# Expert phase: a half tile allowed in expert 0's first group, and each group's half tile transposed and split inside its own first chunk

A Trainium2 kernel in raw Bass, reviewed for correctness before it was run.

## The reference

~~~python
import jax, jax.numpy as jnp
from jax import lax
import numpy as np
D_MODEL = 1024
BATCH = 1
SEQ = 2048
DEPTH = 1
MIX_WIDTH = D_MODEL
GLA_HEADS = 4
GLA_DV = (MIX_WIDTH // 2) // GLA_HEADS
GLA_DK = GLA_DV // 2
GLA_GATE_RANK = 16
GLA_GATE_NORM = 16.0
GLA_CHUNK = 16
RET_HEADS = 4
RET_DK = (MIX_WIDTH // 2) // RET_HEADS
RET_DV = RET_DK
RET_CHUNK = 128
ROPE_BASE = 10000.0
N_EXPERTS = 32
TOP_K = 4
D_EXPERT = D_MODEL
SWIGLU_LIMIT = 7.0
SWIGLU_ALPHA = 1.702
EPS = 1e-6
GLA_QK = GLA_HEADS * GLA_DK
GLA_VW = GLA_HEADS * GLA_DV
RET_QK = RET_HEADS * RET_DK
RET_VW = RET_HEADS * RET_DV
MIX_IN = 2 * GLA_QK + 2 * GLA_VW + GLA_GATE_RANK + 2 * RET_QK + 2 * RET_VW
kernel_name = 'hymba_gla_retnet_moe_adaln'
def rmsnorm(x, w):
    xf = x.astype(jnp.float32)
    y = xf * lax.rsqrt(jnp.mean(xf * xf, axis=-1, keepdims=True) + EPS)
    return (y * w.astype(jnp.float32)).astype(x.dtype)
def layernorm_nobias(x, w):
    xf = x.astype(jnp.float32)
    mu = jnp.mean(xf, axis=-1, keepdims=True)
    var = jnp.mean(jnp.square(xf - mu), axis=-1, keepdims=True)
    return ((xf - mu) * lax.rsqrt(var + EPS) * w.astype(jnp.float32))
def rotary(x, positions):
    half = x.shape[-1] // 2
    inv = ROPE_BASE ** (-jnp.arange(half, dtype=jnp.float32) / half)
    ang = positions.astype(jnp.float32)[..., None] * inv
    cos = jnp.cos(ang)[:, :, None, :]
    sin = jnp.sin(ang)[:, :, None, :]
    x1, x2 = x[..., :half].astype(jnp.float32), x[..., half:].astype(jnp.float32)
    return jnp.concatenate([x1 * cos - x2 * sin, x1 * sin + x2 * cos], axis=-1).astype(x.dtype)
def chunk_state_scan(decay, U):
    def step(S, inp):
        d, u = inp
        return d * S + u, S
    _, prev = lax.scan(step, jnp.zeros_like(U[0]), (decay, U))
    return prev
def gla_chunked(q, k, v, log_a):
    B, S, H, dk = q.shape
    dv = v.shape[-1]
    C = GLA_CHUNK
    N = S // C
    q = q.reshape(B, N, C, H, dk)
    k = k.reshape(B, N, C, H, dk)
    v = v.reshape(B, N, C, H, dv)
    b = jnp.cumsum(log_a.astype(jnp.float32).reshape(B, N, C, H, dk), axis=2)
    causal = jnp.tril(jnp.ones((C, C), dtype=bool))[:, :, None, None]
    diff = b[:, :, :, None] - b[:, :, None, :]
    decay = jnp.exp(jnp.where(causal, diff, -jnp.inf))
    A = jnp.einsum('bntshd,bnshd->bnhts', decay * q[:, :, :, None], k)
    o_intra = jnp.einsum('bnhts,bnshv->bnthv', A, v)
    b_last = b[:, :, -1]
    k_up = k * jnp.exp(b_last[:, :, None] - b)
    U = jnp.einsum('bnshd,bnshv->nbhdv', k_up, v).astype(jnp.float32)
    chunk_decay = jnp.exp(b_last).transpose(1, 0, 2, 3)[..., None]
    S_prev = chunk_state_scan(chunk_decay, U)
    o_inter = jnp.einsum('bnthd,nbhdv->bnthv', q * jnp.exp(b), S_prev)
    return (o_intra + o_inter).reshape(B, S, H, dv)
def retention_chunked(q, k, v, log_gamma):
    B, S, H, dk = q.shape
    dv = v.shape[-1]
    C = RET_CHUNK
    N = S // C
    q = q.reshape(B, N, C, H, dk)
    k = k.reshape(B, N, C, H, dk)
    v = v.reshape(B, N, C, H, dv)
    idx = jnp.arange(C, dtype=jnp.float32)
    rel = idx[:, None] - idx[None, :]
    Dmask = jnp.where((rel >= 0)[None], jnp.exp(rel[None] * log_gamma[:, None, None]), 0.0)
    scores = jnp.einsum('bnthd,bnshd->bnhts', q, k) * Dmask
    o_intra = jnp.einsum('bnhts,bnshv->bnthv', scores, v)
    xi = jnp.exp((idx + 1.0)[:, None] * log_gamma[None, :])
    zeta = jnp.exp((C - 1.0 - idx)[:, None] * log_gamma[None, :])
    U = jnp.einsum('bnshd,bnshv->nbhdv', k * zeta[None, None, :, :, None], v).astype(jnp.float32)
    chunk_decay = jnp.broadcast_to(jnp.exp(C * log_gamma)[None, None, :, None, None], (N, 1, H, 1, 1))
    R_prev = chunk_state_scan(chunk_decay, U)
    o_inter = jnp.einsum('bnthd,nbhdv->bnthv', q * xi[None, None, :, :, None], R_prev)
    return (o_intra + o_inter).reshape(B, S, H, dv)
def hybrid_mixer(h, positions, w_in, w_gk2, b_gk, gla_onorm, ret_onorm, w_out):
    B, S, _ = h.shape
    sizes = [GLA_QK, GLA_QK, GLA_VW, GLA_VW, GLA_GATE_RANK, RET_QK, RET_QK, RET_VW, RET_VW]
    cuts = np.cumsum(sizes)[:-1].tolist()
    proj = h @ w_in
    gq, gk, gv, gg, glr, rq, rk, rv, rg = jnp.split(proj, cuts, axis=-1)
    gq = gq.reshape(B, S, GLA_HEADS, GLA_DK) * (GLA_DK ** -0.5)
    gk = gk.reshape(B, S, GLA_HEADS, GLA_DK)
    gv = gv.reshape(B, S, GLA_HEADS, GLA_DV)
    log_a = jax.nn.log_sigmoid((glr @ w_gk2 + b_gk).astype(jnp.float32)) / GLA_GATE_NORM
    log_a = log_a.reshape(B, S, GLA_HEADS, GLA_DK)
    o_gla = gla_chunked(gq, gk, gv, log_a)
    o_gla = rmsnorm(o_gla.astype(jnp.float32), gla_onorm) * jax.nn.silu(gg.reshape(B, S, GLA_HEADS, GLA_DV).astype(jnp.float32))
    log_gamma = jnp.log(1.0 - jnp.exp2(-5.0 - jnp.arange(RET_HEADS, dtype=jnp.float32)))
    rq = rotary(rq.reshape(B, S, RET_HEADS, RET_DK), positions)
    rk = rotary(rk.reshape(B, S, RET_HEADS, RET_DK), positions) * (RET_DK ** -0.5)
    rv = rv.reshape(B, S, RET_HEADS, RET_DV)
    o_ret = retention_chunked(rq, rk, rv, log_gamma)
    o_ret = layernorm_nobias(o_ret, ret_onorm) * jax.nn.silu(rg.reshape(B, S, RET_HEADS, RET_DV).astype(jnp.float32))
    o = jnp.concatenate([o_gla.reshape(B, S, GLA_VW), o_ret.reshape(B, S, RET_VW)], axis=-1).astype(h.dtype)
    return o @ w_out
def moe_ffn(h, w_router, b_router, w_gu, b_gu, w_down, b_down):
    B, S, D = h.shape
    T = B * S
    hf = h.reshape(T, D)
    logits = (hf @ w_router + b_router).astype(jnp.float32)
    top_val, top_idx = lax.top_k(logits, TOP_K)
    weights = jax.nn.softmax(top_val, axis=-1).astype(h.dtype)
    flat_e = top_idx.reshape(-1)
    order = jnp.argsort(flat_e)
    sorted_e = flat_e[order]
    tok = order // TOP_K
    group_sizes = jnp.bincount(flat_e, length=N_EXPERTS).astype(jnp.int32)
    xs = hf[tok]
    gu = lax.ragged_dot(xs, w_gu, group_sizes) + b_gu[sorted_e]
    gate, up = jnp.split(gu, 2, axis=-1)
    gate = jnp.minimum(gate, SWIGLU_LIMIT)
    up = jnp.clip(up, -SWIGLU_LIMIT, SWIGLU_LIMIT)
    act = (up + 1.0) * (gate * jax.nn.sigmoid(SWIGLU_ALPHA * gate))
    out = lax.ragged_dot(act.astype(h.dtype), w_down, group_sizes) + b_down[sorted_e]
    out = out * weights.reshape(-1)[order][:, None]
    y = jnp.zeros((T, D), dtype=out.dtype).at[tok].add(out)
    return y.reshape(B, S, D).astype(h.dtype)
def setup_inputs(seed: int = 0) -> dict:
    key = jax.random.key(seed)
    ks = jax.random.split(key, 24)
    f32 = jnp.float32
    L, D, E, F = DEPTH, D_MODEL, N_EXPERTS, D_EXPERT
    nrm = lambda k, shape, fan: jax.random.normal(k, shape, f32) * (fan ** -0.5)
    x = jax.random.normal(ks[0], (BATCH, SEQ, D), f32)
    c = jax.random.normal(ks[1], (BATCH, D), f32)
    positions = (jnp.arange(SEQ, dtype=jnp.int32)[None, :]
                 + jax.random.randint(ks[2], (BATCH, 1), 0, 1024, dtype=jnp.int32))
    return {
        'x': x,
        'c': c,
        'positions': positions,
        'w_ada': nrm(ks[3], (L, D, 6 * D), D),
        'b_ada': 0.02 * jax.random.normal(ks[4], (L, 6 * D), f32),
        'norm1': 1.0 + 0.05 * jax.random.normal(ks[5], (L, D), f32),
        'w_in': nrm(ks[6], (L, D, MIX_IN), D),
        'w_gk2': nrm(ks[7], (L, GLA_GATE_RANK, GLA_QK), GLA_GATE_RANK),
        'b_gk': 0.1 * jax.random.normal(ks[8], (L, GLA_QK), f32),
        'gla_onorm': 1.0 + 0.05 * jax.random.normal(ks[9], (L, GLA_DV), f32),
        'ret_onorm': 1.0 + 0.05 * jax.random.normal(ks[10], (L, RET_DV), f32),
        'w_out': nrm(ks[11], (L, MIX_WIDTH, D), MIX_WIDTH),
        'norm2': 1.0 + 0.05 * jax.random.normal(ks[12], (L, D), f32),
        'w_router': nrm(ks[13], (L, D, E), D),
        'b_router': 0.01 * jax.random.normal(ks[14], (L, E), f32),
        'w_gu': nrm(ks[15], (L, E, D, 2 * F), D),
        'b_gu': 0.02 * jax.random.normal(ks[16], (L, E, 2 * F), f32),
        'w_down': nrm(ks[17], (L, E, F, D), F),
        'b_down': 0.02 * jax.random.normal(ks[18], (L, E, D), f32),
        'norm_f': 1.0 + 0.05 * jax.random.normal(ks[19], (D,), f32),
    }
def reference(x, c, positions, w_ada, b_ada, norm1, w_in, w_gk2, b_gk, gla_onorm, ret_onorm,
              w_out, norm2, w_router, b_router, w_gu, b_gu, w_down, b_down, norm_f):
    for l in range(DEPTH):
        mod = jax.nn.silu(c) @ w_ada[l] + b_ada[l]
        sh1, sc1, g1, sh2, sc2, g2 = jnp.split(mod[:, None, :], 6, axis=-1)
        h = rmsnorm(x, norm1[l]) * (1.0 + sc1) + sh1
        x = x + g1 * hybrid_mixer(h, positions, w_in[l], w_gk2[l], b_gk[l],
                                  gla_onorm[l], ret_onorm[l], w_out[l])
        h = rmsnorm(x, norm2[l]) * (1.0 + sc2) + sh2
        x = x + g2 * moe_ffn(h, w_router[l], b_router[l], w_gu[l], b_gu[l], w_down[l], b_down[l])
    return rmsnorm(x, norm_f)
_drawn_inputs = setup_inputs
def setup_inputs(seed=0):
    import zlib
    import numpy as np
    out = dict(_drawn_inputs(seed))
    spreads = {}
    factors = {'b_router': 2.673, 'b_gu': 6.905, 'b_down': 8.0}
    for name, (base, spread) in spreads.items():
        noise = np.random.default_rng([zlib.crc32(name.encode()), seed]).standard_normal(out[name].shape)
        drawn = base * np.exp(spread * noise) if base else spread * noise
        out[name] = __import__('jax').numpy.asarray(drawn.astype(out[name].dtype))
    for name, factor in factors.items():
        out[name] = (out[name] * factor).astype(out[name].dtype)
    return out
~~~

## The kernel before

This version passed the check below.

Parts that the change does not touch are left out, as marked.

~~~python
from contextlib import ExitStack
import numpy as np
import concourse.bass as bass
from concourse import mybir
P = 128
F32 = mybir.dt.float32
F32R = mybir.dt.float32r
I32 = mybir.dt.int32
ALU = mybir.AluOpType
ACT = mybir.ActivationFunctionType
AX_X = mybir.AxisListType.X
D = 1024
S = 2048
NT = S // P
KD = D // P
N = 512
EPS = 1e-6
GH, GDK, GDV, RANK = 4, 64, 128, 16
RH, RDK = 4, 128
GATE_NORM = 16.0
SUB = 32
ROPE_BASE = 10000.0
PROJ = 3584
NC_IN = PROJ // N
GLR = 1536
C_GQ, C_GK, C_GV, C_GG = 0, 256, 512, 1024
C_RQ, C_RK, C_RV, C_RG = 1536, 2048, 2560, 3072
E = 32
TOPK = 4
GT = 3
HALF, HR = GT, P // 2
SLOTS = GT + 1
HALF_BIT = 4
ROWS = S + P
PLACES = E * NT
NG = (S * TOPK - E) // (GT * P) + E
PIECES = 4
SK = KD // PIECES
RAW = 2 * PIECES
FIELDS = 7
LIMIT = 7.0
SIG = 1.702
def w_in_column(chunk):
    return chunk * N + (RANK if chunk * N >= GLR else 0)
class Kit:
    def __init__(self, nc, ctx, phase):
        self.nc, self.ctx, self.phase, self.signals = nc, ctx, phase, []
    def sb(self, name, shape, dt=F32):
        return self.ctx.enter_context(self.nc.sbuf_tensor(f"{self.phase}_{name}", shape, dt))
    def ps(self, name, shape):
        return self.ctx.enter_context(self.nc.psum_tensor(f"{self.phase}_bank_{name}", shape, F32))
    def sem(self, name):
        self.signals.append(self.nc.alloc_semaphore(f"{self.phase}_{name}"))
# ... lines 54 to 129 left out
CONST_AT = constants()[1]
CONST_SHARED = CONST_AT["inv_freq"][0]
GAMMA_TILE = [float(np.exp(P * np.log(1.0 - 2.0 ** (-5.0 - h)))) for h in range(RH)]
def phase_modulation(nc, k, A, keep):
    FIRST = 4
    HK = KD // 2
# ... lines 136 to 143 left out
    HALF = RDK // 2
# ... lines 145 to 151 left out
    TWO_PI = 2 * np.pi
# ... lines 153 to 155 left out
    MAGIC = 12582912.0
# ... lines 157 to 274 left out
def phase_projection(nc, k, A, keep):
    HT = NT // 2
    CHUNKS, QUARTERS = 2 * NC_IN, 4
    QROWS = KD // QUARTERS
# ... lines 279 to 292 left out
    MODS, PIECES = 4, 2
# ... lines 294 to 299 left out
    C_SILU, C_Q, C_K, C_V = (C_GG // N, C_RG // N), C_RQ // N, C_RK // N, C_RV // N
    C_POST = (C_Q, C_K, C_V)
# ... lines 302 to 589 left out
def phase_mixer(nc, k, A, keep):
    FROM = CONST_AT["sum_to"][0]
    own_const = k.sb("const", [P, sum(w for _, w in CONST_AT.values()) - FROM])
    PAIR = GH // 2
    NSUB = P // SUB
    kcols = [SUB * (i + 1) for i in range(NSUB)]
    kfrom = [sum(kcols[:i]) for i in range(NSUB)]
    KW = sum(kcols)
    MOST_EXP = float(np.exp(80.0))
    GV, GG, RK, RV, RG = (n * N for n in range(5))
# ... lines 600 to 617 left out
    R = k.sb("ret_state", [P, RH, RDK])
# ... lines 619 to 638 left out
    with nc.Block() as block:
# ... lines 640 to 696 left out
        def _(pool):
            nc.gpsimd.memset(St[:], 0.0).then_inc(pool_set, 1)
            nc.gpsimd.memset(R[:], 0.0).then_inc(pool_set, 1)
            nc.gpsimd.memset(sg[:], 0.0).then_inc(pool_set, 1)
            nc.gpsimd.memset(qt[:], 0.0).then_inc(pool_set, 1)
            for n in names:
                pool.sem_inc(ev[n], 2)
            def low_rank(t):
                pool.wait_ge(ev["z"], t + 2)
                nc.gpsimd.tensor_copy(glr[:], glr_t[:, bass.ds(t * P, P)]).then_inc(ev["glr"], 1)
            def k_up(t, u, j):
                pool.wait_ge(early_in[u], (j + 1) * 32)
# ... lines 709 to 712 left out
            def gate_weights(u, j):
# ... lines 714 to 716 left out
                c = j >> 2 if isinstance(j, int) else (j >> 2).with_bounds(min_val=0, max_val=1)
                nc.gpsimd.tensor_tensor(at, at, g1[:, bass.ds(c, 1)], ALU.mult).then_inc(w_gated, 1)
            def step(i, u, j):
                if has(i, 1):
# ... lines 721 to 732 left out
        def _(act):
# ... lines 734 to 742 left out
            def sums(t):
                act.wait_ge(ev["run"], t + 3)
                act.wait_ge(ev["exps"], t + 2)
                act.wait_ge(ev["d"], t + 2)
# ... lines 747 to 810 left out
        def _(dve):
# ... lines 812 to 815 left out
            def log_decay(t):
                dve.wait_ge(ev["ln"], t + 3)
                dve.wait_ge(ev["run"], t + 2)
                nc.vector.scalar_tensor_tensor(out=la[:], in0=b_z[:, 0:2 * P], scalar=0.0, in1=az_l[:],
                                               op0=ALU.min, op1=ALU.subtract).then_inc(ev["la"], 1)
# ... lines 821 to 918 left out
        def _(pe):
# ... lines 920 to 926 left out
            def running_sums(t):
# ... lines 928 to 931 left out
                nc.tensor.matmul(b_run[:, 2 * P:4 * P], const("sum_after"), la[:], start=True,
                                 stop=True).then_inc(ev["run"], 1)
            def gla_turn(t, u, j):
                pe.wait_ge(early_in[u], (j + 1) * 32)
# ... lines 936 to 1003 left out
def routing_programs(nc, k, A, keep):
# ... lines 1005 to 1052 left out
    NOWHERE = 3.0e38
    def sync(sp):
        def load_o(i, u):
            sp.wait_ge(ev["t1"], i + 1)
            sp.dma_start(o[:, u], o_t[:, bass.ds(i + 1, 1)]).then_inc(o_in[u], 16)
        def load_x(i, u):
            sp.wait_ge(ev["x2"], i + 1)
            sp.dma_start(x[:, u], x_t[:, bass.ds(i, 1)]).then_inc(x_in[u], 16)
        for u in range(2):
            load_o(u, u)
# ... lines 1063 to 1071 left out
        def store_y(t, u):
            sp.wait_ge(ev["yi"], t + 3)
            sp.sem_inc(wait_carrier, 1)
            for half in range(2):
                sp.dma_start(y_t[half][:, bass.ds(t, 1)], yi[:, u, half * N:(half + 1) * N]).then_inc(y_out[u], 16)
        for u in range(2):
            sp.sem_inc(y_out[u], 32)
# ... lines 1079 to 1091 left out
        sp.sem_inc(rows_left, 1)
    def gpsimd(pool):
        nc.gpsimd.memset(run[:], 0.0).then_inc(pool_set, 1)
        for n in names:
            pool.sem_inc(ev[n], 2)
# ... lines 1097 to 1100 left out
        with pool.Fori(0, NT // 2) as j:
            for u in range(2):
                i = j * 2 + u
                pool.wait_ge(ev["rec"], i + 3)
                pool.sem_inc(wait_carrier, 1)
                for c in range(TOPK):
                    pool.indirect_dma_start(out=keep["places"],
                                            out_offset=bass.IndirectOffsetOnAxis(ap=idx[:, u, c:c + 1], axis=0),
                                            in_=rec[:, u, c], in_offset=None).then_inc(place_out, 16)
                pool.wait_ge(place_out, (i + 1) * 16 * TOPK)
                pool.sem_inc(ev["stored"], 1)
        pool.sem_inc(rows_left, 1)
    def scalar(act):
# ... lines 1114 to 1127 left out
        def step(i, u, j):
# ... lines 1129 to 1141 left out
            act.wait_ge(ev["h2"], now)
            act.dma_start(h2_t[:, bass.ds(i, 1)], h2[:]).then_inc(h2_out, 16)
            act.wait_ge(ev["t2"], now)
            act.wait_ge(ev["lg"], last)
# ... lines 1146 to 1162 left out
    def vector(dve):
# ... lines 1164 to 1167 left out
        SETUP, BEFORE, PER = own.n + 1, 15, 25
# ... lines 1169 to 1196 left out
        def list_places(t, u):
# ... lines 1198 to 1215 left out
            own(nc.vector.tensor_copy(rec[:, u, :, 0], const("token")[:, bass.ds(t, 1)].to_broadcast([P, TOPK])))
            nc.vector.tensor_copy(rec[:].bitcast(F32)[:, u, :, 1], wj[:]).then_inc(ev["rec"], 1)
        def step(i, u, j):
            now, last = i + 3, i + 2
# ... lines 1220 to 1241 left out
            own(nc.vector.max(best[:], lg[:]))
            nc.vector.tensor_scalar(neg[:], best[:, 0:1], -1.0, None, ALU.mult).then_inc(ev["lgs"], 1)
            own(nc.vector.memset(best[:, TOPK:8], NOWHERE))
            dve.sem_inc(wait_carrier, 1)
# ... lines 1246 to 1260 left out
        residual(0, 0, 0, 0)
        for_tiles(dve, step)
        own.base, own.n = SETUP + NT * PER - BEFORE, 0
        list_places(NT - 1, 1)
        first_rows(NT - 1, 1, NT // 2 - 1)
        dve.sem_inc(rows_left, 1)
        fin = Steps(dve, k.sem("fin"))
        def over_from(name):
            fin(nc.vector.tensor_tensor(over[:], run[:].unsqueeze(2).to_broadcast([P, E, NT]),
                                        const(name).unsqueeze(1).to_broadcast([P, E, NT]), ALU.is_gt))
        over_from("tile_from")
        fin(nc.vector.tensor_reduce(tiles[:], over[:], AX_X, ALU.add))
        fin(nc.vector.tensor_scalar(run[:, 0:1], run[:, 0:1], float(HR), None, ALU.add))
        fin(nc.vector.tensor_scalar(tiles[:, 0:1], tiles[:, 0:1], 1.0, None, ALU.max))
        over_from("full_from")
        fin(nc.vector.tensor_scalar(over[:, :, 0], run[:], 0.0, None, ALU.is_gt))
        fin(nc.vector.tensor_reduce(full[:], over[:], AX_X, ALU.add))
        fin(nc.vector.tensor_reduce(groups[:], over[:, :, 0:NT:GT], AX_X, ALU.add))
        fin(nc.vector.tensor_tensor(halves[:], tiles[:], full[:], ALU.subtract))
        dve.sem_inc(table_ready, 1)
        dve.wait_ge(table_t, 1)
        for i, turned in enumerate((gT, tT, hT)):
            fin(nc.vector.tensor_copy(turned[:], wt[0:E, i * P:(i + 1) * P]))
        dve.sem_inc(table_ready, 1)
        dve.wait_ge(table_t, 2)
        for i, sums in enumerate((cumg, cumt, cumh)):
            fin(nc.vector.tensor_copy(sums[:], sm[:, i * E:(i + 1) * E]))
        fin(nc.vector.tensor_copy(table[:, 4:5], cumg[:, E - 1:E]))
        fin(nc.vector.tensor_tensor(table[:, 5:6], cumt[:, E - 1:E], tiles[:, E - 1:E], ALU.add))
# ... lines 1290 to 1324 left out
    def tensor(pe):
# ... lines 1326 to 1397 left out
        nc.tensor.matmul(sm[:, E:2 * E], tT[:], const("before")[0:E, 0:E], start=True, stop=True)
        nc.tensor.matmul(sm[:, 2 * E:3 * E], hT[:], const("before")[0:E, 0:E], start=True, stop=True).then_inc(table_t, 1)
        pe.wait_ge(table_step, 1)
        for f in range(FIELDS):
# ... lines 1402 to 1405 left out
def expert_programs(nc, k, A, keep):
    const = keep["const"]
    NCH, NGU = 6, 4
# ... lines 1409 to 1426 left out
    (word_set, rec_in, g2_in, g2_set, bias_in, hi_done, lo_done, mm_done, read_done, sg_done, act_done,
     ta_done, ahi_done, alo_done, tx_done, xhi_done, xlo_done, rows_in, y_out0, y_out1, clip_step, wait_carrier,
     sg_set, word_step, next_set, token_set, share_set, rest_in, pad_set, half_step) = k.sems(
         "word_set rec_in g2_in g2_set bias_in hi_done lo_done mm_done read_done sg_done act_done "
         "ta_done ahi_done alo_done tx_done xhi_done xlo_done rows_in y_out0 y_out1 clip_step wait_carrier "
         "sg_set word_step next_set token_set share_set rest_in pad_set half_step")
    rows_left, LEFT = keep["rows_left"], 5
# ... lines 1434 to 1437 left out
    MOST_GATE = SIG * LIMIT / (1.0 + np.exp(-SIG * LIMIT))
# ... lines 1439 to 1446 left out
    EXPERT, TILES, BEFORE, PLACE, COUNT, TOTAL, HALVES = range(FIELDS)
    WORD = 1 << 23
    def field(eng, g, f, most):
        return eng.value_load(table[0:1, bass.ds(g * FIELDS + f, 1)], min_val=0, max_val=most)
    def load_word(eng, g):
        return eng.value_load(word[0:1, bass.ds(g, 1)], min_val=0, max_val=WORD - 1)
    def full_tiles(w, shift=0):
        return (w >> shift) & (HALF_BIT - 1)
    def half_tiles(w, shift=0):
        return (w >> (shift + 2)) & 1
    def place_in(w, after=0):
        return ((w >> 14) + after).with_bounds(min_val=0, max_val=PLACES - 1)
    class Group:
        def __init__(self, eng, g):
            self.word = load_word(eng, g)
            self.T, self.H = full_tiles(self.word), half_tiles(self.word)
            self.nT, self.nH = full_tiles(self.word, 3), half_tiles(self.word, 3)
            self.U, self.nU = self.T + self.H, self.nT + self.nH
            self.before = (self.word >> 6) & 255
            self.g = g
        def has(self, t):
            return self.H > 0 if t == HALF else self.T > t
        def chunk_tile(self, c, t):
            if t == HALF:
                return self.before * NCH + self.U * (c + 1) + 1
            return self.before * NCH + self.U * c + (t + 2)
        def chunks_before(self, c):
            return self.before * NCH + self.U * c + 1
        def pair_tile(self, q, t):
            if t == HALF:
                return self.before * 2 + self.U * (q + 1) + 1
            return self.before * 2 + self.U * q + (t + 2)
        def turn(self, t):
            return self.before + self.H + t if t else self.before
        def landed(self, tiles):
            return (self.before + tiles) * 16 + 16
        def pieces(self, n):
            return self.g * (PIECES * NCH) + (n + RAW)
    def sync(sp):
        sp.wait_ge(rows_left, LEFT)
        sp.sem_inc(hi_done, PIECES)
        sp.sem_inc(lo_done, RAW + PIECES)
        sp.sem_inc(read_done, 1)
        sp.wait_ge(rows_in, 16)
        sp.dma_start(g2[:], keep["mods"][:, 3]).then_inc(g2_in, 16)
        sp.wait_ge(word_set, 1)
        sp.wait_ge(rows_in, full_tiles(load_word(sp, 0)) * 16)
        sp.sem_inc(wait_carrier, 1)
        count = field(sp, 0, COUNT, NG)
        with sp.Fori(0, NG) as g:
            with sp.If(count > g):
                G = Group(sp, g)
                expert = field(sp, g, EXPERT, E - 1)
                def load(n, of):
                    sp.wait_ge(lo_done, G.pieces(n - RAW + 1))
                    sp.dma_start(raw[:, n % RAW], expert_piece(A, of, n % (PIECES * NCH))).then_inc(raw_in[n % RAW], 16)
                sp.wait_ge(act_done, G.before * 2 + 1)
                sp.dma_start(bias[:], gu_b[bass.ds(expert, 1), :].rearrange("o n -> (o n)").partition_broadcast(P)
                             ).then_inc(bias_in, 16)
# ... lines 1506 to 1512 left out
    def gpsimd(pool):
        for s in (ta_done, alo_done, act_done):
            pool.sem_inc(s, 1)
        pool.sem_inc(tx_done, 1)
        def fetch_tile(t, rows=P):
            pool.indirect_dma_start(out=xs[0:rows, t], out_offset=None, in_=keep["h2"],
                                    in_offset=bass.IndirectOffsetOnAxis(ap=next_token[0:rows, t:t + 1], axis=0)
                                    ).then_inc(rows_in, 16)
        pool.wait_ge(rec_in, 16)
        nc.gpsimd.tensor_copy(next_token[:, 0:GT], rec[:, 0:GT, 0]).then_inc(next_set, 1)
        pool.wait_ge(next_set, 1)
        pool.sem_inc(wait_carrier, 1)
        fetch_tile(0)
        nc.gpsimd.memset(rec[:, PLACES:], S).then_inc(pad_set, 1)
        pool.wait_ge(pad_set, 1)
        nc.gpsimd.memset(xs[HR:P, HALF], 0.0).then_inc(pad_set, 1)
        nc.gpsimd.memset(act_row[HR:P, HALF], 0.0).then_inc(pad_set, 1)
        pool.wait_ge(rows_in, 16)
        pool.wait_ge(word_set, 1)
        first = full_tiles(load_word(pool, 0))
        for t in range(1, GT):
            with pool.If(first > t):
                fetch_tile(t)
        for half in range(2):
            pool.dma_start(keep["y"][half][S:S + 1, 0:NG + 1].bitcast(I32), word[:]).then_inc(y_out[half], 16)
        pool.wait_ge(rest_in, 16)
        pool.wait_ge(pad_set, 3)
        count, total = field(pool, 0, COUNT, NG), field(pool, 0, TOTAL, NG * SLOTS)
        with pool.Fori(0, NG) as g:
            with pool.If(count > g):
                G = Group(pool, g)
                next_word = load_word(pool, g + 1)
                with pool.If(G.nT > 0):
                    pool.wait_ge(tx_done, G.before + G.U + 1)
                    pool.sem_inc(wait_carrier, 1)
                    place = place_in(next_word)
                    nc.gpsimd.tensor_copy(next_token[:, 0:GT], rec[:, bass.ds(place, GT), 0]).then_inc(next_set, 1)
                    place = place_in(next_word, G.nT)
                    nc.gpsimd.tensor_copy(next_token[:, HALF:SLOTS], rec[:, bass.ds(place, 1), 0]).then_inc(next_set, 1)
                    pool.wait_ge(next_set, g * 2 + 3)
                    pool.sem_inc(wait_carrier, 1)
                    for t in range(GT):
                        with pool.If(G.nT > t):
                            fetch_tile(t)
                    with pool.If(G.nH > 0):
                        fetch_tile(HALF, HR)
                for half in range(2):
                    pool.wait_ge(y_out[half], G.landed(0))
                    pool.sem_inc(wait_carrier, 1)
                place = place_in(G.word)
                nc.gpsimd.tensor_copy(token[:, 0:GT], rec[:, bass.ds(place, GT), 0]).then_inc(token_set, 1)
                nc.gpsimd.tensor_copy(share[:, 0:GT], rec[:].bitcast(F32)[:, bass.ds(place, GT), 1]).then_inc(share_set, 1)
                place = place_in(G.word, G.T)
                nc.gpsimd.tensor_copy(token[:, HALF:SLOTS], rec[:, bass.ds(place, 1), 0]).then_inc(token_set, 1)
                nc.gpsimd.tensor_copy(share[:, HALF:SLOTS], rec[:].bitcast(F32)[:, bass.ds(place, 1), 1]).then_inc(share_set, 1)
                pool.wait_ge(token_set, g * 2 + 2)
                pool.sem_inc(wait_carrier, 1)
                for c in (NGU, NGU + 1):
                    for t in range(SLOTS):
                        with pool.If(G.has(t)):
# ... lines 1573 to 1575 left out
                            pool.indirect_dma_start(
                                out=keep["y"][c - NGU],
                                out_offset=bass.IndirectOffsetOnAxis(ap=token[0:rows, t:t + 1], axis=0),
                                in_=weighted_at(c, t), in_offset=None, compute_op=ALU.add).then_inc(y_out[c - NGU], 16)
        for half in range(2):
            pool.wait_ge(y_out[half], total * 16 + 16)
    def scalar(act):
        act.wait_ge(rows_left, LEFT)
        listed = keep["places"].rearrange("(p q) c -> p q c", p=P)
        act.dma_start(rec[:, 0:GT], listed[:, 0:GT]).then_inc(rec_in, 16)
        for s in raw_in:
            act.sem_inc(s, 16)
        for s in mm_piece:
            act.sem_inc(s, 1)
        def weights_hi(g, n, freed):
# ... lines 1591 to 1593 left out
            nc.scalar.copy(whi[c % 2][:, j * SK:(j + 1) * SK], raw[:, n % RAW]).then_inc(hi_done, 1)
        def rows_hi(turn, t):
            act.wait_ge(tx_done, turn + 2)
            n = HR if t == HALF else P
            for b in range(2):
                nc.scalar.copy(xhi[:, t, 4 * b:4 * b + 4, 0:n], tx[:, b, :, 0:n]).then_inc(xhi_done, 1)
        nc.scalar.activation(act_row[:, 0, 0:1], const("eps"), ACT.Silu).then_inc(sg_set, 1)
        act.wait_ge(sg_set, 1)
        act.wait_ge(rows_in, 16)
        act.dma_start(rec[:, GT:PLACES], listed[:, GT:PLACES]).then_inc(rest_in, 16)
        rows_hi(0, 0)
        act.wait_ge(word_set, 1)
        count = field(act, 0, COUNT, NG)
        with act.Fori(0, NG) as g:
            with act.If(count > g):
                G = Group(act, g)
                nT = G.nT
                def activations_hi(q, t):
                    act.wait_ge(ta_done, G.pair_tile(q, t))
                    n = HR if t == HALF else P
                    nc.scalar.copy(ahi[:, t, 4 * q:4 * q + 4, 0:n], ta[:, :, 0:n]).then_inc(ahi_done, 1)
                def gate(q, t):
                    act.wait_ge(read_done, G.chunk_tile(2 * q, t))
                    out, gate_in = (act_row[0:HR, t], half_gu[:]) if t == HALF else (act_row[:, t], gu[:, t % 2])
                    nc.scalar.activation(out, gate_in, ACT.Silu, scale=SIG).then_inc(sg_done, 1)
                def own_rows_hi(t):
                    with act.If(G.T > t):
                        rows_hi(G.turn(t), t)
                for n in range(PIECES, 2 * PIECES + PIECES // 2):
                    if n % 2 == 0 and n // 2 - 1 < GT:
                        own_rows_hi(n // 2 - 1)
                    weights_hi(g, n, G.chunks_before(n // PIECES - 1))
                for t in range(SLOTS):
                    with act.If(G.has(t)):
                        if t < 2:
                            act.wait_ge(y_out[t], G.landed(0))
                        gate(0, t)
                for n in range(2 * PIECES + PIECES // 2, 4 * PIECES):
                    weights_hi(g, n, G.chunks_before(n // PIECES - 1))
                for t in range(SLOTS):
                    with act.If(G.has(t)):
                        activations_hi(0, t)
                for n in range(4 * PIECES, 4 * PIECES + PIECES // 2):
                    weights_hi(g, n, G.chunks_before(3))
                for t in range(SLOTS):
                    with act.If(G.has(t)):
                        gate(1, t)
                for n in range(4 * PIECES + PIECES // 2, 5 * PIECES + PIECES // 2):
                    weights_hi(g, n, G.chunks_before(n // PIECES - 1))
                activations_hi(1, 0)
                with act.If(nT > 0):
                    rows_hi(G.before + G.U, 0)
                for n in range(5 * PIECES + PIECES // 2, 6 * PIECES):
                    weights_hi(g, n, G.chunks_before(NGU))
                for t in range(1, SLOTS):
                    with act.If(G.has(t)):
                        activations_hi(1, t)
                with act.If(G.nH > 0):
                    rows_hi(G.before + G.U + 1, HALF)
                for half in range(2):
                    with act.If(nT > 0):
                        for n in range(half * PIECES // 2, (half + 1) * PIECES // 2):
                            weights_hi(g + 1, n, G.chunks_before(NGU + 1))
                act.nop()
    def vector(dve):
        dve.wait_ge(rows_left, LEFT)
        dve.wait_ge(keep["table_t"], 3)
        own = Steps(dve, word_step)
        own(nc.vector.tensor_copy(table[:].rearrange("o (g f) -> o f g", f=FIELDS),
                                  keep["fields"].rearrange("o (f g) -> o f g", f=FIELDS)))
        fields = table[:].rearrange("o (g f) -> o g f", f=FIELDS)
# ... lines 1665 to 1672 left out
        def weights_lo(g, n):
# ... lines 1674 to 1676 left out
            nc.vector.tensor_tensor(wlo[c % 2][:, rows], raw[:, n % RAW], whi[c % 2][:, rows],
                                    ALU.subtract).then_inc(lo_done, 1)
        def rows_lo(turn, t):
            n = HR if t == HALF else P
            for b in range(2):
                dve.wait_ge(xhi_done, turn * 2 + (b + 1))
                at = slice(4 * b, 4 * b + 4)
                out = xhi[:, t, at, HR:P] if t == HALF else xlo[:, t, at]
                nc.vector.tensor_tensor(out, tx[:, b, :, 0:n], xhi[:, t, at, 0:n], ALU.subtract).then_inc(xlo_done, 1)
        def join(G, c):
            dve.wait_ge(mm_done, G.chunk_tile(c, HALF))
# ... lines 1688 to 1692 left out
            ins.then_inc(half_step, 1)
            dve.wait_ge(half_step, G.halves * 8 + (c + 1 if c < NGU else 2 * c - 3))
        def gate_bias(G, g, q, t):
            c = 2 * q
            if t == HALF:
                if q == 0:
                    dve.wait_ge(y_out[1], G.landed(0))
                    dve.wait_ge(act_done, G.before * 2 + 1)
                else:
                    dve.wait_ge(act_done, G.pair_tile(0, HALF))
                join(G, c)
                nc.vector.tensor_tensor(half_gu[:], acc[0:HR, bank(c, t)], half_lo[:], ALU.add).then_inc(read_done, 1)
                return
            if q == 0 and t == 0:
# ... lines 1707 to 1709 left out
            if q == 0 and t < 2:
                dve.wait_ge(act_done, G.before * 2 + 1)
            elif t < 2:
                dve.wait_ge(act_done, G.before * 2 + G.U + 1)
            else:
                dve.wait_ge(sg_done, G.pair_tile(q, t - 2) - 1)
# ... lines 1716 to 1718 left out
        def up_times_gate(G, q, t):
# ... lines 1720 to 1733 left out
            if t < 2:
                dve.wait_ge(sg_done, G.before * 2 + G.U * (q + 1))
            else:
                dve.wait_ge(act_done, G.pair_tile(q, t - 2))
# ... lines 1738 to 1740 left out
            dve.wait_ge(read_done, G.chunk_tile(c, t))
            nc.vector.tensor_scalar(gu[:, u], gu[:, u], LIMIT + 1.0, 1.0 - LIMIT, ALU.min, ALU.max).then_inc(clip_step, 1)
            dve.wait_ge(clip_step, G.pair_tile(q, t) - 1)
            nc.vector.scalar_tensor_tensor(out=act_row[:, t], in0=act_row[:, t], scalar=float(MOST_GATE),
                                           in1=gu[:, u], op0=ALU.min, op1=ALU.mult).then_inc(act_done, 1)
        for b in range(2):
            dve.wait_ge(xhi_done, b + 1)
            nc.vector.tensor_tensor(xlo[:, 0, 4 * b:4 * b + 4], tx[:, b], xhi[:, 0, 4 * b:4 * b + 4],
                                    ALU.subtract).then_inc(xlo_done, 1)
        dve.wait_ge(g2_in, 16)
        nc.vector.tensor_scalar(g2[:], g2[:], 1.0 / SIG, None, ALU.mult).then_inc(g2_set, 1)
        dve.wait_ge(g2_set, 1)
        count = field(dve, 0, COUNT, NG)
        with dve.Fori(0, NG) as g:
            with dve.If(count > g):
                G = Group(dve, g)
# ... lines 1757 to 1763 left out
                def weigh(c, t):
                    cols = slice((c - NGU) * N, (c - NGU + 1) * N)
                    if t == HALF:
                        join(G, c)
                        nc.vector.tensor_tensor(half_lo[:], acc[0:HR, bank(c, t)], half_lo[:], ALU.add).then_inc(half_step, 1)
                        dve.wait_ge(half_step, G.halves * 8 + 2 * (c - 1))
                        nc.vector.scalar_tensor_tensor(out=weighted_at(c, t), in0=half_lo[:], scalar=share[0:HR, t:t + 1],
                                                       in1=g2[0:HR, cols], op0=ALU.mult, op1=ALU.mult).then_inc(read_done, 1)
                        return
                    dve.wait_ge(mm_done, G.chunk_tile(c, t))
                    if c == NGU and t == 0:
                        dve.wait_ge(share_set, G.g * 2 + 2)
                    if c == NGU + 1 and t == 0:
                        dve.wait_ge(y_out[1], G.landed(0))
                    if c == NGU + 1 and t == 1:
                        dve.wait_ge(y_out[0], G.landed(G.U))
                    nc.vector.scalar_tensor_tensor(
                        out=weighted_at(c, t), in0=acc[:, bank(c, t)],
                        scalar=share[:, t:t + 1],
                        in1=g2[:, cols], op0=ALU.mult, op1=ALU.mult).then_inc(read_done, 1)
                def own_rows_lo(t):
                    with dve.If(G.T > t):
                        rows_lo(G.turn(t), t)
                for c in range(NGU):
                    for n in range(PIECES):
                        if c == 0 and n % 2 == 0:
                            own_rows_lo(n // 2 + 1)
                        weights_lo(g, PIECES * (c + 1) + n)
                    for t in range(SLOTS):
                        with dve.If(G.has(t)):
                            if c == 2:
                                activations_lo(0, t)
                            if c % 2 == 0:
                                gate_bias(G, g, c // 2, t)
                            else:
                                up_times_gate(G, c // 2, t)
                activations_lo(1, 0)
                for n in range(5 * PIECES, 5 * PIECES + PIECES // 2):
                    weights_lo(g, n)
                with dve.If(nT > 0):
                    rows_lo(G.before + G.U, 0)
                for n in range(5 * PIECES + PIECES // 2, 6 * PIECES):
                    weights_lo(g, n)
                weigh(NGU, 0)
                for t in range(1, SLOTS):
                    with dve.If(G.has(t)):
                        activations_lo(1, t)
                        weigh(NGU, t)
                with dve.If(G.nH > 0):
                    rows_lo(G.before + G.U + 1, HALF)
                with dve.If(nT > 0):
                    for n in range(PIECES):
                        weights_lo(g + 1, n)
                for t in range(SLOTS):
                    with dve.If(G.has(t)):
                        weigh(NGU + 1, t)
                dve.nop()
    def tensor(pe):
        ident = const("ident")
        def rows(t):
            for s in range(KD):
                mm = nc.tensor.transpose(tx[:, s // 4, s % 4], xs[:, t, s * P:(s + 1) * P], ident)
# ... lines 1826 to 1833 left out
        pe.wait_ge(rows_left, LEFT)
        pe.wait_ge(rows_in, 16)
        pe.wait_ge(xlo_done, 2)
        rows(0)
        pe.wait_ge(word_set, 1)
        pe.wait_ge(pad_set, 3)
        count = field(pe, 0, COUNT, NG)
        with pe.Fori(0, NG) as g:
            with pe.If(count > g):
                G = Group(pe, g)
                nT = G.nT
                def next_row():
                    with pe.If(nT > 0):
                        pe.wait_ge(rows_in, (G.before + G.U + G.nU) * 16)
                        pe.wait_ge(xlo_done, (G.before + G.U) * 2 + 2)
                        rows(0)
                def next_half():
                    with pe.If(G.nH > 0):
                        pe.wait_ge(xlo_done, (G.before + G.U) * 2 + 4)
                        rows(HALF)
                def own_rows(t):
                    with pe.If(G.T > t):
                        pe.wait_ge(rows_in, (G.before + G.U) * 16)
                        pe.wait_ge(xlo_done, G.turn(t) * 2 + 2)
                        rows(t)
                for c in range(NCH):
                    pe.wait_ge(lo_done, G.pieces(PIECES * c + 1))
                    for t in range(SLOTS):
                        with pe.If(G.has(t)):
                            if c == 0:
                                pe.wait_ge(xlo_done, G.before * 2 + 6 if t == HALF else G.turn(t) * 2 + 4)
                            if t > 0:
                                pe.wait_ge(read_done, G.chunk_tile(c - 1, t) if c else G.chunks_before(0))
                            elif c >= 2:
                                pe.wait_ge(read_done, G.chunk_tile(c - 2, 0))
                            a_hi, a_lo = (xhi, xlo) if c < NGU else (ahi, alo)
                            for s in range(KD):
                                if s and s % SK == 0:
                                    mm.then_inc(mm_piece[s // SK - 1], 1)
                                    if t == 0:
                                        pe.wait_ge(lo_done, G.pieces(PIECES * c + s // SK + 1))
                                if c == 2 and s == KD - 1:
                                    activations(G, 0, t)
                                if c == NGU - 1 and t == 1 and s == KD - 1:
                                    activations(G, 1, 0)
                                if c == NGU and t > 0 and s == 0:
                                    activations(G, 1, t)
                                if c == NGU and t == 0:
                                    if s == 0:
                                        pe.wait_ge(alo_done, G.before * 2 + G.U + 1)
                                    if s == KD // 2:
                                        with pe.If(G.T < 2):
                                            activations(G, 1, t)
                                        next_row()
                                if c == NGU + 1 and t == 0 and s == 2:
                                    next_half()
                                if c == NGU and s == KD // 2:
                                    pe.wait_ge(alo_done, G.pair_tile(1, t))
                                if c == 0 and s == 1 and t + 1 < GT:
                                    own_rows(t + 1)
                                out, w_hi, w_lo = acc[:, bank(c, t)], whi[c % 2][:, s], wlo[c % 2][:, s]
                                if t == HALF:
                                    nc.tensor.matmul(out, a_hi[:, t, s], w_hi, start=(s == 0), stop=False)
                                    mm = nc.tensor.matmul(out, a_hi[:, t, s], w_lo, start=False, stop=(s == KD - 1))
                                else:
                                    mm = split_product(nc, out, a_hi[:, t, s], a_lo[:, t, s], w_hi, w_lo, s == 0,
                                                       s == KD - 1)
                            mm.then_inc(mm_done, 1)
                pe.wait_ge(read_done, G.chunk_tile(NGU, 0))
                pe.nop()
    return sync, gpsimd, scalar, vector, tensor
def phase_tokens(nc, k, A, keep):
# ... lines 1906 to 1932 left out
def phase_finish(nc, k, A, keep):
    const = keep["const"]
    SLOTS = 4
# ... lines 1936 to 1980 left out
def program(nc, A, out):
    def dram(name, shape, dt=F32):
        return nc.dram_tensor(name, shape, dt, kind="Internal").ap()
    with ExitStack() as ctx:
# ... lines 1985 to 1993 left out
        keep["out"] = out
        def run(phase):
            with ExitStack() as c:
                k = Kit(nc, c, phase.__name__[6:9])
# ... lines 1998 to 2022 left out
_INS = ['x', 'c', 'positions', 'w_ada', 'b_ada', 'norm1', 'w_in', 'w_gk2', 'b_gk', 'gla_onorm', 'ret_onorm', 'w_out',
        'norm2', 'w_router', 'b_router', 'w_gu', 'b_gu', 'w_down', 'b_down', 'norm_f']
def kernel(**inputs):
# ... lines 2026 to 2030 left out
    A = {n: nc.dram_tensor("in_" + n, a.shape, mybir.dt.from_np(a.dtype), kind="ExternalInput").ap()
         for n, a in arrays.items()}
    out = nc.dram_tensor("out", (1, S, D), F32, kind="ExternalOutput").ap()
# ... lines 2034 to 2037 left out
~~~

## The change

The first expert was rounded up to full tiles because nothing fetched or transposed a half tile ahead of the first group. The change lets expert 0 have a half tile like any other expert, keeping at least one full tile for it. The half tile's transpose and hi/lo split move from the tail of the previous group into the group's own first chunk, right after its last full tile. Turn numbers, row counts and the first-group fetch are adjusted to match.

~~~diff
--- before.py
+++ after.py
@@ -1269,12 +1269,12 @@
             fin(nc.vector.tensor_tensor(over[:], run[:].unsqueeze(2).to_broadcast([P, E, NT]),
                                         const(name).unsqueeze(1).to_broadcast([P, E, NT]), ALU.is_gt))
         over_from("tile_from")
         fin(nc.vector.tensor_reduce(tiles[:], over[:], AX_X, ALU.add))
-        fin(nc.vector.tensor_scalar(run[:, 0:1], run[:, 0:1], float(HR), None, ALU.add))
         fin(nc.vector.tensor_scalar(tiles[:, 0:1], tiles[:, 0:1], 1.0, None, ALU.max))
         over_from("full_from")
         fin(nc.vector.tensor_scalar(over[:, :, 0], run[:], 0.0, None, ALU.is_gt))
+        fin(nc.vector.tensor_scalar(over[:, 0:1, 0], over[:, 0:1, 0], 1.0, None, ALU.max))
         fin(nc.vector.tensor_reduce(full[:], over[:], AX_X, ALU.add))
         fin(nc.vector.tensor_reduce(groups[:], over[:, :, 0:NT:GT], AX_X, ALU.add))
         fin(nc.vector.tensor_tensor(halves[:], tiles[:], full[:], ALU.subtract))
         dve.sem_inc(table_ready, 1)
@@ -1461,8 +1461,9 @@
             self.word = load_word(eng, g)
             self.T, self.H = full_tiles(self.word), half_tiles(self.word)
             self.nT, self.nH = full_tiles(self.word, 3), half_tiles(self.word, 3)
             self.U, self.nU = self.T + self.H, self.nT + self.nH
+            self.half_at = self.T * self.H
             self.before = (self.word >> 6) & 255
             self.g = g
         def has(self, t):
             return self.H > 0 if t == HALF else self.T > t
@@ -1476,9 +1477,9 @@
             if t == HALF:
                 return self.before * 2 + self.U * (q + 1) + 1
             return self.before * 2 + self.U * q + (t + 2)
         def turn(self, t):
-            return self.before + self.H + t if t else self.before
+            return self.before + (self.T if t == HALF else t)
         def landed(self, tiles):
             return (self.before + tiles) * 16 + 16
         def pieces(self, n):
             return self.g * (PIECES * NCH) + (n + RAW)
@@ -1489,9 +1490,10 @@
         sp.sem_inc(read_done, 1)
         sp.wait_ge(rows_in, 16)
         sp.dma_start(g2[:], keep["mods"][:, 3]).then_inc(g2_in, 16)
         sp.wait_ge(word_set, 1)
-        sp.wait_ge(rows_in, full_tiles(load_word(sp, 0)) * 16)
+        word0 = load_word(sp, 0)
+        sp.wait_ge(rows_in, (full_tiles(word0) + half_tiles(word0)) * 16)
         sp.sem_inc(wait_carrier, 1)
         count = field(sp, 0, COUNT, NG)
         with sp.Fori(0, NG) as g:
             with sp.If(count > g):
@@ -1536,8 +1538,15 @@
         for half in range(2):
             pool.dma_start(keep["y"][half][S:S + 1, 0:NG + 1].bitcast(I32), word[:]).then_inc(y_out[half], 16)
         pool.wait_ge(rest_in, 16)
         pool.wait_ge(pad_set, 3)
+        first_word = load_word(pool, 0)
+        place = place_in(first_word, full_tiles(first_word))
+        nc.gpsimd.tensor_copy(next_token[:, HALF:SLOTS], rec[:, bass.ds(place, 1), 0]).then_inc(next_set, 1)
+        pool.wait_ge(next_set, 2)
+        pool.sem_inc(wait_carrier, 1)
+        with pool.If(half_tiles(first_word) > 0):
+            fetch_tile(HALF, HR)
         count, total = field(pool, 0, COUNT, NG), field(pool, 0, TOTAL, NG * SLOTS)
         with pool.Fori(0, NG) as g:
             with pool.If(count > g):
                 G = Group(pool, g)
@@ -1548,9 +1557,9 @@
                     place = place_in(next_word)
                     nc.gpsimd.tensor_copy(next_token[:, 0:GT], rec[:, bass.ds(place, GT), 0]).then_inc(next_set, 1)
                     place = place_in(next_word, G.nT)
                     nc.gpsimd.tensor_copy(next_token[:, HALF:SLOTS], rec[:, bass.ds(place, 1), 0]).then_inc(next_set, 1)
-                    pool.wait_ge(next_set, g * 2 + 3)
+                    pool.wait_ge(next_set, g * 2 + 4)
                     pool.sem_inc(wait_carrier, 1)
                     for t in range(GT):
                         with pool.If(G.nT > t):
                             fetch_tile(t)
@@ -1618,11 +1627,17 @@
                     nc.scalar.activation(out, gate_in, ACT.Silu, scale=SIG).then_inc(sg_done, 1)
                 def own_rows_hi(t):
                     with act.If(G.T > t):
                         rows_hi(G.turn(t), t)
+                def own_half_hi(after):
+                    with act.If(G.half_at == after):
+                        rows_hi(G.turn(HALF), HALF)
                 for n in range(PIECES, 2 * PIECES + PIECES // 2):
-                    if n % 2 == 0 and n // 2 - 1 < GT:
-                        own_rows_hi(n // 2 - 1)
+                    if n % 2 == 0 and n // 2 - 1 <= GT:
+                        t = n // 2 - 1
+                        if t < GT:
+                            own_rows_hi(t)
+                        own_half_hi(t)
                     weights_hi(g, n, G.chunks_before(n // PIECES - 1))
                 for t in range(SLOTS):
                     with act.If(G.has(t)):
                         if t < 2:
@@ -1647,10 +1662,8 @@
                     weights_hi(g, n, G.chunks_before(NGU))
                 for t in range(1, SLOTS):
                     with act.If(G.has(t)):
                         activations_hi(1, t)
-                with act.If(G.nH > 0):
-                    rows_hi(G.before + G.U + 1, HALF)
                 for half in range(2):
                     with act.If(nT > 0):
                         for n in range(half * PIECES // 2, (half + 1) * PIECES // 2):
                             weights_hi(g + 1, n, G.chunks_before(NGU + 1))
@@ -1783,13 +1796,19 @@
                         in1=g2[:, cols], op0=ALU.mult, op1=ALU.mult).then_inc(read_done, 1)
                 def own_rows_lo(t):
                     with dve.If(G.T > t):
                         rows_lo(G.turn(t), t)
+                def own_half_lo(after):
+                    with dve.If(G.half_at == after):
+                        rows_lo(G.turn(HALF), HALF)
                 for c in range(NGU):
                     for n in range(PIECES):
                         if c == 0 and n % 2 == 0:
                             own_rows_lo(n // 2 + 1)
+                            own_half_lo(n // 2 + 1)
                         weights_lo(g, PIECES * (c + 1) + n)
+                    if c == 0:
+                        own_half_lo(GT)
                     for t in range(SLOTS):
                         with dve.If(G.has(t)):
                             if c == 2:
                                 activations_lo(0, t)
@@ -1808,10 +1827,8 @@
                 for t in range(1, SLOTS):
                     with dve.If(G.has(t)):
                         activations_lo(1, t)
                         weigh(NGU, t)
-                with dve.If(G.nH > 0):
-                    rows_lo(G.before + G.U + 1, HALF)
                 with dve.If(nT > 0):
                     for n in range(PIECES):
                         weights_lo(g + 1, n)
                 for t in range(SLOTS):
@@ -1846,11 +1863,12 @@
                     with pe.If(nT > 0):
                         pe.wait_ge(rows_in, (G.before + G.U + G.nU) * 16)
                         pe.wait_ge(xlo_done, (G.before + G.U) * 2 + 2)
                         rows(0)
-                def next_half():
-                    with pe.If(G.nH > 0):
-                        pe.wait_ge(xlo_done, (G.before + G.U) * 2 + 4)
+                def own_half(after):
+                    with pe.If(G.half_at == after):
+                        pe.wait_ge(rows_in, (G.before + G.U) * 16)
+                        pe.wait_ge(xlo_done, G.turn(HALF) * 2 + 2)
                         rows(HALF)
                 def own_rows(t):
                     with pe.If(G.T > t):
                         pe.wait_ge(rows_in, (G.before + G.U) * 16)
@@ -1860,9 +1878,9 @@
                     pe.wait_ge(lo_done, G.pieces(PIECES * c + 1))
                     for t in range(SLOTS):
                         with pe.If(G.has(t)):
                             if c == 0:
-                                pe.wait_ge(xlo_done, G.before * 2 + 6 if t == HALF else G.turn(t) * 2 + 4)
+                                pe.wait_ge(xlo_done, G.turn(t) * 2 + 4)
                             if t > 0:
                                 pe.wait_ge(read_done, G.chunk_tile(c - 1, t) if c else G.chunks_before(0))
                             elif c >= 2:
                                 pe.wait_ge(read_done, G.chunk_tile(c - 2, 0))
@@ -1884,14 +1902,14 @@
                                     if s == KD // 2:
                                         with pe.If(G.T < 2):
                                             activations(G, 1, t)
                                         next_row()
-                                if c == NGU + 1 and t == 0 and s == 2:
-                                    next_half()
                                 if c == NGU and s == KD // 2:
                                     pe.wait_ge(alo_done, G.pair_tile(1, t))
-                                if c == 0 and s == 1 and t + 1 < GT:
-                                    own_rows(t + 1)
+                                if c == 0 and s == 1 and t < GT:
+                                    if t + 1 < GT:
+                                        own_rows(t + 1)
+                                    own_half(t + 1)
                                 out, w_hi, w_lo = acc[:, bank(c, t)], whi[c % 2][:, s], wlo[c % 2][:, s]
                                 if t == HALF:
                                     nc.tensor.matmul(out, a_hi[:, t, s], w_hi, start=(s == 0), stop=False)
                                     mm = nc.tensor.matmul(out, a_hi[:, t, s], w_lo, start=False, stop=(s == KD - 1))
~~~

## The check

The check is the build for the chip, then a run in the instruction-level simulator with its race detector on. The run must end, and the outputs must be finite and agree with the reference within bounds. The ways it can end:

A. it passes
B. a data race: two accesses to the same memory (SBUF, PSUM or DRAM) that nothing orders, a PSUM bank conflict among them
C. a semaphore race: a wait that different increments can meet, or an increment or clear that is not ordered with a wait and can change what the wait sees
D. deadlock or hang: instructions wait on each other for ever, whether the build finds the cycle, the simulator stops, or the run times out
E. NaN or inf turns up in an output or on the way
F. wrong values: finite, but they differ from the reference by more than the check allows
G. a read of memory that was never written or still holds another tile's data, or an access out of bounds
H. the build refuses the kernel: no space, an operand or instruction that the hardware rules do not allow, or a check of the builder such as low-precision accumulation
I. the chip stops the program with an error

## The review, before the run

**Turn order (highest risk).** `turn` is now `before + t` for full tiles and `before + T` for the half. PE, ScalarE and VectorE must all visit the turns in that order.
- PE: tile 0 is transposed by the previous group's `next_row`. At `c == 0 and s == 1` of tile t come `own_rows(t + 1)` and then `own_half(t + 1)`. `half_at = T * H` equals t+1 only when t is the last full tile, so `has(t)` holds there. With H=0 it is 0 and never matches 1..3.
- ScalarE: n=4, 6, 8 give t=1, 2, 3. T=1 takes the half at n=4, T=2 at n=6, T=3 at n=8.
- VectorE: n=0 and n=2 give 1 and 2, and `own_half_lo(GT)` follows the loop.

All three agree.

**`xlo_done` and `tx_done` counts.** PE's first wait, `pe.wait_ge(xlo_done, 2)`, implies a seed of 2, and each turn adds 2. For T=3, H=1, before=b:
- The half may overwrite `tx` at `turn(HALF)*2+2` = 2b+8, which is the seed plus turns up to b+2.
- Its matmul waits for 2b+10, its own two splits included.
- The next `rows(0)` waits `(before+U)*2+2` = 2b+10, the same point.
- `rows_hi` waits `tx_done` at turn+2 over a seed of 1, and `rows_lo` waits `xhi_done` at turn*2+b+1. Both remain exact.

**Deadlock, T=3, H=1.**
- PE reaches `own_half(3)` at tile 2, s=1. It needs chunk-0 weights, already split, and turn b+2.
- ScalarE at n=8 does the half before `weights_hi(g, 8, ...)`, whose freed count is `chunks_before(1)` and needs chunk 0's first piece finished on all four tiles. The other order would have hung.
- VectorE does the half before `gate_bias`. T=1 and T=2 follow the same argument with fewer turns.

**Buffers.**
- `xhi[:, HALF]` is overwritten only after `tx_done` from a transpose that PE issues after the previous group's chunks 0 to 3. Tiles 1 and 2 already rely on this.
- `xs[0:HR, HALF]` is refilled only after `pool.wait_ge(tx_done, G.before + G.U + 1)`, which now covers the half's own turn.
- The half's `tx` write sits inside an `acc` accumulation, as `own_rows` already did with the same `tx` tensor, so no new bank pairing appears.

**First group on GpSimd.**
- `next_set` becomes 2 before the loop and gains 2 per trip, so `g * 2 + 4` is exact. The gather waits for 2.
- The copy reads `rec` after `rest_in` and `pad_set`, and writes only column HALF while gathers may still read columns 1 and 2.
- PE's `rows_in` wait of `(before+U)*16` includes the new gather.
- SP's wait for T+H tiles has no cycle. `rest_in` comes from ScalarE after only the first 16 counts and needs no weights from SP.

**Tables.**
- `tiles` was already taken from the unmodified `run`. For run=150, tiles=2, full=1, halves=1. For run=0, the two maxima give tiles=full=1 and halves=0.
- Prefix sums and `TOTAL` are built for all experts. `HALVES` is 0 before expert 0 and counts its half afterwards.
- One `fin` step was removed and one added, so the step count stands.

**Removed ordering.** The old `next_half` also waited for the next tile 0's split. Chunk 0 still waits `turn(0)*2+4` itself, and no other shown user needed the old place.

**Numerics.** The half keeps its hi|lo packing in 128 columns, with rows 64 to 127 of `xs` zeroed before PE passes `pad_set` 3.

**Least trusted place.** `self.half_at = self.T * self.H` with `If(G.half_at == after)` is the first visible product of two runtime values and the first runtime equality. Expressions already shift, mask, add and compare, so support is likely, but no shown line proves it. The left-out word packing must also carry H for group 0; single-group experts already needed that.

A 87%, B 2%, C 1%, D 3%, E 0.5%, F 2%, G 1%, H 3%, I 0.5%.

Forecast: A

## The result

The version passed the check. It also gave the right result on a Trainium2 chip.

## An earlier try

An earlier version of this change failed with a semaphore race:

~~~text
SemaphoreRace: SP (I-7379) waits for semaphore $167 tok_rows_in >= 32, which can be met by Pool (I-7786) (incremented it to 32) and also by Pool (I-7832) (incremented it to 48): on hardware the wait may pass after either.
~~~

From that version to this one:

~~~diff
--- before.py
+++ after.py
@@ -1485,19 +1485,20 @@
             return self.g * (PIECES * NCH) + (n + RAW)
     def sync(sp):
         sp.wait_ge(rows_left, LEFT)
         sp.sem_inc(hi_done, PIECES)
         sp.sem_inc(lo_done, RAW + PIECES)
         sp.sem_inc(read_done, 1)
         sp.wait_ge(rows_in, 16)
         sp.dma_start(g2[:], keep["mods"][:, 3]).then_inc(g2_in, 16)
         sp.wait_ge(word_set, 1)
-        sp.wait_ge(rows_in, full_tiles(load_word(sp, 0)) * 16)
+        word0 = load_word(sp, 0)
+        sp.wait_ge(rows_in, (full_tiles(word0) + half_tiles(word0)) * 16)
         sp.sem_inc(wait_carrier, 1)
         count = field(sp, 0, COUNT, NG)
         with sp.Fori(0, NG) as g:
             with sp.If(count > g):
                 G = Group(sp, g)
                 expert = field(sp, g, EXPERT, E - 1)
                 def load(n, of):
                     sp.wait_ge(lo_done, G.pieces(n - RAW + 1))
                     sp.dma_start(raw[:, n % RAW], expert_piece(A, of, n % (PIECES * NCH))).then_inc(raw_in[n % RAW], 16)
~~~

## Which parts matter

Each of these was run through the same check:

- the change without its part at lines 1540 to 1552 (from `count, total = field(pool, 0, COUNT, NG), field(pool, 0, TOTAL, NG * S`) of the kernel before: deadlocked ("DeadlockException: Deadlock detected! / simulate(): machine quiescent with 8 timeline(s) still parked — deadlock: /   core 0 I-13110: parked on SemWait { wait: SyncWait { sync_type: semaphore, id: 167, ant_name: Some("tok_rows_in"), wait_mode: sem_ge_reg, wait_value: None, wait_reg: Some("PE_tmp_11200") }, receive_overhead_ns: 12 }")
- the change without its part at lines 1850 to 1893 (from `def next_half():`) of the kernel before: deadlocked ("DeadlockException: Deadlock detected! / simulate(): machine quiescent with 20 timeline(s) still parked — deadlock: /   core 0 I-11466: parked on DeviceAcquire { device: Engine { engine: PE, component: WAIT_STAGE }, role: OTHER, parts: DeviceParts { mask: 65535, mode: 0 } }")

## Why

**What the check exercised.** The earlier try fixes the first group's shape. It waited for `full_tiles(load_word(sp, 0)) * 16`, and the tool printed that as `>= 32`, so T = 2 in group 0. Adding `half_tiles(word0)` removed the report, so H = 1 and the gather counted to 48 was the half tile. The new path therefore ran in group 0 with U = 3.

**SP's wait on `rows_in`.** Pool issues the half gather before its loop, and nothing SP does after its wait holds that gather back. With SP waiting for 32, the increment to 48 was unordered with the wait. The shipped line counts every gather Pool issues before the loop: `(full_tiles(word0) + half_tiles(word0)) * 16` = 48. Dropping the `half_tiles` term gives the SemaphoreRace printed above. The printed lines do not fully show how group 1's gathers are ordered against this wait. The clean run shows only that the detector accepted it.

**The gather for group 0's half.** The run without Pool's part deadlocked with a PE register wait on `tok_rows_in`.
- Pool then issues only two gathers before the loop, so `rows_in` stops at 32.
- In code order PE's first wait needing more is `own_rows(1)`, at c = 0, t = 0, s = 1. It asks for `(G.before + G.U) * 16` = 48, and `rows(1)` comes after it.
- Pool's next gather stands behind `pool.wait_ge(tx_done, G.before + G.U + 1)` = 4. PE has brought `tx_done` only to 2, the seed plus `rows(0)`.

Each waits for the other. The tool names the semaphore and the engine; the trip is counted from the code.

That part also held the change from `g * 2 + 3` to `g * 2 + 4`. `next_set` now stands at 2 before trip 0 and gains 2 per trip. Keeping +3 would let the wait pass with the second copy, column HALF, unfinished. That slip alone was not run.

**One turn order on three engines.** PE, ScalarE and VectorE must all place the half after the last full tile. With T = 2, `half_at` is 2:
- PE calls `own_half(2)` in chunk 0, tile 1.
- ScalarE calls `own_half_hi(2)` at n = 6.
- VectorE calls `own_half_lo(2)` at n = 2 of c = 0.

The run without PE's part deadlocked. Its printed line names only PE's WAIT_STAGE, so the cycle comes from the code:
- ScalarE, at n = 6, waits for `tx_done` 4. PE has made 3, from the seed, `rows(0)` and `rows(1)`.
- VectorE, at n = 2, waits for ScalarE's split of the half, before its third `weights_lo`. `lo_done` stands at 12 + 2 = 14.
- PE, in chunk 1, tile 0, s = 4, waits for `G.pieces(7)` = 15. Its next transpose into `tx` comes later, in `next_row`.

**`tx` and `xhi` reuse.** `own_half` waits `G.turn(HALF) * 2 + 2` before overwriting `tx`, which is the seed of 2 plus all earlier turns. The half's matmul waits two more, `G.turn(t) * 2 + 4`, for its own split. Keeping the old `G.before * 2 + 6` would be met in group 0 by the seed and turns 0 and 1, before the half was split. That slip alone was not run.

**Tables.** Removing the `HR` bump lets expert 0 have a half. The new maximum on `over[:, 0:1, 0]` keeps `full` at 1 or more. It matters only when expert 0 has no rows, and no run above shows that case.

**Not settled.** T = 1 or T = 3 with a half in a given group, and expert 0 with no rows, are not shown by any run. They rest on the same counting.

## On a chip

This version also gave the right result on a Trainium2 chip, though one run does not try every order in which gathers can land. The Trainium skill's page on DMA bandwidth and descriptors says that with several DMAs in flight on one semaphore, a partial count does not tell which data has landed. The `rows_in` waits traced here for group 0, SP's and that of `own_rows(1)`, ask for the total of the gathers Pool issues before its loop.

## The review in hindsight

The forecast was right. The deciding step was tracing PE, ScalarE and VectorE to the same place for the half at T = 1, 2 and 3. The run without PE's part shows that the kernel does not finish when PE alone keeps the old place for the half. The `rows_in` total including the new gather was also checked, and the run without Pool's part bears it out. The doubt about `half_at` as a runtime product and equality is closed: it built and ran.

There is one real flaw. For SP's wait the review argues only that there is no cycle: "SP's wait for T+H tiles has no cycle." That closes deadlock and leaves the semaphore race unexamined, yet this is the line where the earlier try failed. The question to ask was whether SP's wait could be met by one increment of `rows_in` and also by another. The half gather stands in Pool's code before the loop and depends neither on the completion of tile 1's gather nor on anything SP does after its wait, so a wait for T tiles alone could be met by either increment. The H term is what removed that report, and the review gave C 1% without examining that race.

## What to carry to other kernels

When a change adds a producer to a counting semaphore, recount every wait on it on every engine, including waits whose data the new transfer does not touch. Check each for a race as well as for a cycle: a wait for a partial total can be met by the wrong increment. When a step that several engines share moves to another place in their streams, write out the order in which each engine reaches it for every count of tiles. One engine left in the old order can stop the others.
